# A change to a kernel

A Trainium2 kernel in raw Bass. Each change is traced through the code before it is run; then its result is given, and at the end why.

## The inputs

From the reference program:

~~~python
D_MODEL = 1024
BATCH = 1
SEQ = 512
DEPTH = 2
MLA_HEADS = 8
QK_NOPE_DIM = 64
QK_ROPE_DIM = 32
V_HEAD_DIM = 64
Q_LORA_RANK = 384
KV_LORA_RANK = 256
ROPE_THETA = 10000.0
Q_BLOCK = 128
MLA_WIDTH = MLA_HEADS * V_HEAD_DIM
POOL_WINDOWS = (2, 4, 8, 16)
POOL_GROUP_DIM = 64
POOL_WIDTH = len(POOL_WINDOWS) * POOL_GROUP_DIM
SG_HEADS = 4
SG_HEAD_DIM = 64
SG_WIDTH = SG_HEADS * SG_HEAD_DIM
SG_CHUNK = 128
D_MIX = MLA_WIDTH + POOL_WIDTH + SG_WIDTH
IN_COLS = Q_LORA_RANK + KV_LORA_RANK + QK_ROPE_DIM + POOL_WIDTH + 2 * SG_WIDTH
D_FF = -(-(8 * D_MODEL) // (3 * 256)) * 256
EPS = 1e-6
GRID_W = 64
CTX_LEN = 256
N_EVEN = (DEPTH + 1) // 2
N_ODD = DEPTH // 2
H_A = 4
DK_A = 128
DV_A = 128
H_B = 4
DK_B = 64
DV_B = 128
CONV_W = 3
CHUNK = 32
MIX_W = H_A * DV_A + H_B * DV_B
N_HEADS_C = 8
N_KV_C = 2
GROUP_C = N_HEADS_C // N_KV_C
HEAD_DIM = 128
AXIS_DIM = HEAD_DIM // 2
D_QKV_C = (N_HEADS_C + 2 * N_KV_C) * HEAD_DIM
D_FF_2 = ((8 * D_MODEL // 3 + 255) // 256) * 256
def setup_inputs(seed=0):
    out = dict(first_inputs(seed))
    for name, value in second_inputs(seed + 1).items():
        if name != "x":
            out[name + "_2"] = value
    return out
def setup_inputs(seed=0):
    import zlib
    import numpy as np
    out = dict(_drawn_inputs(seed))
    spreads = {}
    factors = {'q_norm': 8.0,
     'kv_norm': 6.834,
     'norm_g_2': 2.742,
     'hgrn_lb_2': 4.798,
     'ab_out_g_2': 8.0,
     'attn_qk_g_2': 8.0}
    for name, (base, spread) in spreads.items():
        noise = np.random.default_rng([zlib.crc32(name.encode()), seed]).standard_normal(out[name].shape)
        drawn = base * np.exp(spread * noise) if base else spread * noise
        out[name] = __import__('jax').numpy.asarray(drawn.astype(out[name].dtype))
    for name, factor in factors.items():
        out[name] = (out[name] * factor).astype(out[name].dtype)
    return out
~~~

## The kernel

This version passes the check below. Parts that the changes do not touch are left out, as marked.

~~~python
from contextlib import ExitStack, contextmanager
import numpy as np
import concourse.bass as bass
from concourse import mybir
F32 = mybir.dt.float32
F32R = mybir.dt.float32r
I32 = mybir.dt.int32
ALU = mybir.AluOpType
ACT = mybir.ActivationFunctionType
AX = mybir.AxisListType
P = 128
T = 512
TC = 256
D = 1024
KD = D // P
DEPTH = 2
EPS = 1e-6
QL, KVL, ROPE, POOLW, SGW = 384, 256, 32, 256, 256
# ... lines 19 to 29 left out
HA = 4
# ... lines 31 to 34 left out
    def did(self, engine, *names):
        self.n[engine] = self.n.get(engine, 0) + 1
        self.also(engine, *names)
        return 1
# ... lines 39 to 42 left out
    def at(self, engine, name, i=None):
        marks, bodies = self.known
        if not marks:
            return 1
        n, loop = marks[engine, name]
        if loop is None:
            return n
        body, times = bodies[engine, loop]
        return n + (times - 1 if i is None else i) * body
# ... lines 52 to 66 left out
    def turns(self, engine, handle, name, times, done=0):
# ... lines 68 to 75 left out
def tables():
    cols = {}
# ... lines 78 to 86 left out
    col = np.zeros((P, 4))
# ... lines 88 to 93 left out
    row, column = (t // 64).astype(np.float32), (t % 64).astype(np.float32)
# ... lines 95 to 107 left out
    same = s // CHUNK == q // CHUNK
# ... lines 109 to 117 left out
    gates = np.zeros((P, P))
# ... lines 119 to 123 left out
    at, parts = {}, []
    for name, a in cols.items():
        a = np.ascontiguousarray(a, np.float32)
        at[name] = (sum(x.shape[1] for x in parts), a.shape[1])
        parts.append(a)
    return np.concatenate(parts, axis=1), at
def build(nc, a, out, scratch, known):
    tally = Tally(known)
    did, at, now = tally.did, tally.at, tally.now
    ctx = ExitStack()
    with ctx:
# ... lines 135 to 146 left out
        def lay(start, *wanted):
            made = []
            for name, shape, dtype in wanted:
                made.append(place(name, shape, dtype, start))
                start += (size(shape) + 31) // 32 * 32
            return (*made, start)
# ... lines 153 to 157 left out
        sq = keep("sq", [P, 2, T])
        ht = keep("ht", [P, 2, T])
        rstd = keep("rstd", [P, T])
        ncol, eps = keep("ncol", [P, 40]), keep("eps", [P, 1])
        ident, ones = keep("ident", [P, P]), keep("ones", [P, P])
# ... lines 163 to 172 left out
        conv, g_ab, g_qk, gate_b = keep("conv", [P, 3, 4]), keep("g_ab", [P, KD]), keep("g_qk", [P, 2]), keep("gate_b", [16, 1])
        mlast = keep("mlast", [64, 1])
        dec = keep("dec", [P, 2, 4])
        arena = cursor[0]
        pool_inv, trig, stage = lay(arena, ("pool_inv", [P, 2, T], F32), ("trig", [P, T], F32))
        krope, end = lay(stage, ("krope", [P, T], F32))
        ug, vg, end = lay(end, ("ug", [P, 2, T], F32), ("vg", [P, 4, SGW], F32))
        latents = end
        cqH, cqL, ckH, ckL, end = lay(end, ("cqH", [P, 3, T], F32R), ("cqL", [P, 3, T], F32R),
                                      ("ckH", [P, 2, T], F32R), ("ckL", [P, 2, T], F32R))
        latq, latkv, vend = lay(end, ("latq", [P, 3, T], F32), ("latkv", [P, 2, T], F32))
        vtok, _ = lay(end, ("vtok", [P, 4, NH * VD], F32))
        pm, pt0, send = lay(vend, ("pm", [P, 4, T], F32), ("pt0", [P, 4, T], F32))
        pt1, _ = lay(latents, ("pt1", [P, 4, T], F32))
        pt = (pt0, pt1)
        prow, vstage = lay(vend, ("prow", [P, 2, T + 2 * PAD], F32))
        pw, pd, vr, _ = lay(vstage, ("pw", [P, 2, T + 2 * PAD], F32), ("pd", [P, 2, T], F32), ("vr", [P, 16], F32))
        vsq, _ = lay(vstage, ("vsq", [P, 4 * SGW], F32))
        qT, kend = lay(send, ("qT", [P, NH, T], F32))
        kT, end1 = lay(kend, ("kT", [P, NH, T], F32))
        posi, posf, posn, _ = lay(send, ("posi", [P, T], I32), ("posf", [P, T], F32), ("posn", [P, T], F32))
        smx, _ = lay(end1, ("smx", [P, 4, 4], F32))
        FH, FL, silu, _ = lay(stage, ("FH", [P, QUARTERS[0], T], F32R), ("FL", [P, QUARTERS[0], T], F32R), ("silu", [P, 2, T], F32))
        w_s, w_sT, b_s, w_p, sgrow, _ = lay(stage + 76 * 1024, ("w_s", [P, 4, P], F32), ("w_sT", [P, 4, P], F32), ("b_s", [1, 4 * P], F32),
                                            ("w_p", [P, 2, P], F32), ("sgrow", [P, SGW], F32))
        kc, vc, carryA, carryB, lasting = lay(arena, ("kc", [P, 2, TC], F32), ("vc", [P, 2, 2 * P], F32),
                                              ("carryA", [P, 2, HA, P], F32), ("carryB", [P, 2, 2, 2 * P], F32))
        run32, run128, see, hide, place_, gates, lasting2 = lay(
            lasting, ("run32", [P, T], F32), ("run128", [P, T], F32), ("see", [P, 2, P], F32), ("hide", [P, 2, P], F32),
            ("place", [P, 8, P], F32), ("gates", [P, P], F32))
        place_r, _ = lay(lasting2 - size([P, P]) - size([P, 8, P]), ("place_r", [P, 8, P], F32R))
        silu1, _ = lay(arena, ("silu1", [P, 2, T], F32))
        FH1, FL1, ctxend = lay(lasting2, ("FH1", [P, QUARTERS[0], T], F32R), ("FL1", [P, QUARTERS[0], T], F32R))
        cH, cL, ctxT1, _ = lay(lasting2, ("cH", [P, KD, TC], F32R), ("cL", [P, KD, TC], F32R), ("ctxT1", [P, KD, TC], F32))
        ctxin2, _ = lay(lasting2, ("ctxin2", [P, 2, D], F32))
        ctxin, _ = lay(stage + 76 * 1024, ("ctxin", [P, 2, D], F32))
# ... lines 209 to 211 left out
        class Latent:
            def __init__(self):
# ... lines 214 to 216 left out
                fr = lambda name, *shape: (f"t_{name}", [P, *shape], F32R)
                self.qa, self.ga, self.gb, s0, s1, self.va, self.vb, self.qb, self.kb, self.bg, last = lay(
                    lasting2, f("qa", HA, N), f("ga", HA, N), f("gb", HA, N), f("s0", HA, N), f("s1", HA, N), f("va", N // P, 4 * P),
                    f("vb", N // P, HA, P + 4), f("qb", 2, N), f("kb", 2, N), f("bg", N))
                self.s = (s0, s1)
                part = lasting2 + 3 * size([P, HA, N])
                whole = part + 2 * size([P, HA, N])
                self.braw, _ = lay(last, f("braw", HA, N + 2))
# ... lines 225 to 231 stand in the diff
                self.states, logs = [], inner
                for z in range(2):
                    states, logs = lay(logs, f(f"states{z}", TC // CHUNK + 1, P))
# ... lines 235 to 242 stand in the diff
                self.FH, self.FL, e = lay(lasting2, fr("FH", QUARTERS[0], N), fr("FL", QUARTERS[0], N))
                assert e <= part
                self.silu = ht
                self.y2, _ = lay(adaend, f("y2", KD, N))
        class Pass:
            def __init__(self, n, N, start):
                self.n, self.N = n, N
                f = lambda name, *shape: (f"{n}_{name}", [P, *shape], F32)
                fr = lambda name, *shape: (f"{n}_{name}", [P, *shape], F32R)
# ... lines 252 to 254 left out
        class ContextPass:
            def __init__(self):
# ... lines 257 to 259 left out
                fr = lambda name, *shape: (f"c_{name}", [P, *shape], F32R)
# ... lines 261 to 266 left out
                part = ctxend + 3 * size([P, HA, N])
# ... lines 268 to 279 left out
                self.cs, self.st = (cs0, cs1), (self.st0, self.st1)
                self.FH, self.FL, self.silu, e = lay(h_region, fr("FH", QUARTERS[0], N), fr("FL", QUARTERS[0], N), f("silu", 2, N))
                assert e <= h_region + 14 * 1024
                self.y2, _ = lay(PT_.last, f("y2", KD, N))
                self.nH, self.nL, _ = lay(lowest, fr("nH", KD, N), fr("nL", KD, N))
                self.kH, self.kL, e = lay(arena + size([P, 2, TC]) + size([P, 2, 2 * P]), fr("kH", KD, N), fr("kL", KD, N))
                assert e <= lasting2
# ... lines 287 to 292 stand in the diff
        j_y, _ = lay(j_end, ("j_y", [P, KD, T], F32))
        PM = Pass("m", T, lasting)
        xin, _ = lay(latents, ("xin", [P, 4, D], F32))
        xtok, _ = lay(lasting + 28 * 1024, ("xtok", [P, 4, D], F32))
        gdiag, _ = lay(arena, ("gdiag", [P, KD, P], F32))
        G = [ctx.enter_context(nc.psum_tensor(f"G{i}", [P, 512], F32)) for i in range(4)]
        S = [ctx.enter_context(nc.psum_tensor(f"S{i}", [P, 512], F32)) for i in range(2)]
        M = [ctx.enter_context(nc.psum_tensor(f"M{i}", [P, 512], F32)) for i in range(2)]
# ... lines 301 to 303 left out
        pe_done, act_done, dve_done = sem("pe_done"), sem("act_done"), sem("dve_done")
        raw_loaded = [[sem(f"raw_loaded{b}_{part}") for part in range(2)] for b in range(2)]
# ... lines 306 to 330 left out
        for name, n, cols in names:
# ... lines 332 to 368 left out
        UNITS = 4 * HA
# ... lines 370 to 377 left out
        def _(sp):
# ... lines 379 to 390 left out
            def modulation(c):
# ... lines 392 to 399 left out
                rows = a["ada_w_2"][l][KD // 2 * P * (h % 2):KD // 2 * P * (h % 2 + 1), block * 4 * P:block * 4 * P + 4 * P]
# ... lines 401 to 460 left out
            def first_block_weights(l):
# ... lines 462 to 468 left out
                rows = w.rearrange("(k p) m -> p k m", p=P)
# ... lines 470 to 586 left out
        def _(act):
            def here():
                return now("act")
# ... lines 590 to 608 left out
            def root(n, count, width, bank=M[0]):
                if n in ("t.n2", "m.n2", "m.n1"):
                    act.wait_ge(pe_done, at("pe", f"{n}.sq{KD - 1}"))
                    nc.scalar.activation(rstd[0:1, :], M[0][0:1, :], ACT.Copy).then_inc(act_done, did("act", f"{n}.row"))
                act.wait_ge(pe_done, at("pe", f"{n}.sum"))
                if root_before[0]:
                    act.wait_ge(pe_done, at("pe", root_before[0]))
                nc.scalar.activation(bank[:, 0:count], bank[:, 0:count], ACT.Sqrt, bias=eps[:, 0:1], scale=1.0 / width).then_inc(act_done, did("act", f"{n}.root"))
                root_before[0] = f"{n}.bc"
# ... lines 618 to 812 left out
            def context_recurrence():
                ps, N = PC, TC
                ig, lf, mm_, bl, ra, rb, wi, wk, em = (t[0:64, :] for t in ps.rows)
# ... lines 816 to 944 left out
            def latent_columns():
                ps, n = PT_, "t"
                c = first["t.ab"]
                def evict(dst, name, j, bank, func=ACT.Copy, **kw):
                    act.wait_ge(pe_done, at("pe", f"t.{name}{j}"))
                    nc.scalar.activation(dst[:, j, :], bank[:, :], func, **kw).then_inc(act_done, did("act", f"t.{name}{j}"))
# ... lines 951 to 983 left out
                act.wait_ge(pe_done, at("pe", "t.bg"))
                nc.scalar.activation(ps.bg[0:16, :], S[0][0:16, :], ACT.Identity, bias=gate_b[:, 0:1]).then_inc(act_done, did("act", "t.bg"))
                hi(c + 14)
                act.wait_ge(ctx_out, 16)
                for d in range(2):
                    for j in range(HA):
                        act.wait_ge(pe_done, at("pe", f"t.af{d}.{j}"))
# ... lines 991 to 996 stand in the diff
                    for j in range(count):
                        t, bank = first_tile[q] + j, G[(first_unit[q] + j) % 2]
# ... lines 999 to 1007 left out
                        next(between, None)
                for _ in between:
# ... lines 1010 to 1016 stand in the diff
                    else:
                        act.wait_ge(act_done, at("act", f"t.k1.{HA - 1}"))
                    for d in range(2):
                        nc.scalar.activation(ps.logs[:, h % 2, d, :], ps.s[d][:, h, :], ACT.Ln, bias=ones[:, 0:1], scale=lbn[:, d, h:h + 1])\
                            .then_inc(act_done, did("act", f"t.log{h}"))
                def decays(u):
                    e1, e2 = (ht[:, i, u % 2 * TC:u % 2 * TC + TC] for i in range(2))
                    act.wait_ge(dve_done, at("dve", f"t.A{u}.x"))
                    nc.scalar.activation(e2, e1, ACT.Exp, scale=-1.0).then_inc(act_done, did("act", f"t.A{u}.e2"))
                    nc.scalar.activation(ps.steps[:, u % 4, :], ps.steps[:, u % 4, :], ACT.Exp).then_inc(act_done, did("act", f"t.A{u}.step"))
                    act.wait_ge(act_done, at("act", f"t.A{u}.e2"))
                    nc.scalar.activation(e1, e1, ACT.Exp).then_inc(act_done, did("act", f"t.A{u}.e1"))
                def keys(u):
# ... lines 1030 to 1032 left out
                    nc.scalar.activation(rstd[:, 0:TC], G[2][:, 0:TC], ACT.Copy).then_inc(act_done, did("act", f"t.A{u}.kt"))
                logs(0)
                for s in range(-2, UNITS + 2):
                    if 0 <= s < UNITS:
                        keys(s)
                    if s % 4 == 1 and s // 4 + 1 < HA:
                        logs(s // 4 + 1)
                    if s + 2 < UNITS:
# ... lines 1041 to 1065 stand in the diff
                        h, d, p, half, _ = unit(u)
                        act.wait_ge(dve_done, at("dve", f"t.B{u}.x"))
                        if u == 0:
                            act.wait_ge(dve_done, at("dve", "t.colA"))
                        for q in range(2):
# ... lines 1071 to 1090 stand in the diff
                    nc.scalar.activation(hH[:, k, :], ht[:, k % 2, :], ACT.Copy).then_inc(act_done, did("act", f"t.m.H{k}"))
            def key_values():
# ... lines 1093 to 1104 left out
                for g in range(2):
                    act.wait_ge(pe_done, at("pe", "k.k1"))
                    nc.scalar.activation(kc[:, g, :], S[0][:, g * TC:g * TC + TC], ACT.Copy).then_inc(act_done, did("act", f"k.k{g}"))
                hi(c + 3)
                for k in range(TC // P):
                    act.wait_ge(pe_done, at("pe", "k.v1"))
                    nc.scalar.activation(vc[:, k, :], S[1][:, k * 2 * P:k * 2 * P + 2 * P], ACT.Copy).then_inc(act_done, did("act", f"k.v{k}"))
                yield
                act.wait_ge(act_done, at("act", "k.k1"))
                act.wait_ge(dve_done, at("dve", f"k.n1.L{KD - 1}"))
                nc.scalar.activation(sq[:, 0, :], kc[:, :, :].rearrange("p g t -> p (g t)"), ACT.Square).then_inc(act_done, did("act", "k.nk.sq"))
# ... lines 1116 to 1118 left out
            def projected(n, y, N, K, after=()):
                c = first[f"{n}.o"]
                for k in range(K):
                    act.wait_ge(pe_done, at("pe", f"{n}.o{k}"))
                    nc.scalar.activation(y[:, k, :], G[k % 4][:, 0:N], ACT.Copy).then_inc(act_done, did("act", f"{n}.y{k}"))
# ... lines 1124 to 1226 left out
        def _(dve):
            V = nc.vector
            def here():
                return now("dve")
# ... lines 1231 to 1530 left out
                def own(ins, name):
                    return ins.then_inc(dve_done, did("dve", f"c.{name}"))
# ... lines 1533 to 1570 left out
            def context_recurrence():
                ps, N, nsc, nch = PC, TC, PC.sc, PC.ch
                def own(ins, name):
                    return ins.then_inc(dve_done, did("dve", f"c.{name}"))
# ... lines 1575 to 1657 left out
                own(V.tensor_copy(ig, S[0][0:64, 0:N]), "ig")
                own(V.tensor_copy(lf, S[0][64:128, 0:N]), "fr")
# ... lines 1660 to 1664 left out
                own(V.tensor_scalar(em, em, 1.0, None, ALU.add), "onef")
                yield
                dve.wait_ge(act_done, at("act", "c.lnf"))
                own(V.scalar_tensor_tensor(lf, lf, 0.0, em, ALU.min, ALU.subtract), "lf")
# ... lines 1669 to 1675 left out
                own(V.tensor_tensor(ra, ig, bl, ALU.subtract), "ra")
                own(V.tensor_tensor(rb, bl, mrow, ALU.subtract), "rb")
                dve.wait_ge(dve_done, here())
                for d in range(2):
                    r = slice(32 * d, 32 * d + 32)
                    for t in range(nsc):
# ... lines 1682 to 1684 left out
                        end = q * P if d else q * P + P - 1
                        own(V.tensor_scalar(wi[r, cut], rb[r, cut], prev, None, ALU.add), f"wi{d}{t}")
                        own(V.tensor_scalar(wk[r, cut], ra[r, cut], rb[r, end:end + 1], None, ALU.add), "wk")
# ... lines 1688 to 1760 left out
                gates_of = lambda k: ps.ga[:, k, :] if k < HA else ps.gb[:, k - HA, :]
# ... lines 1762 to 1817 left out
            def second_half(ps, x, p, between=iter(())):
# ... lines 1819 to 1822 left out
                if n == "m":
                    added_sums("m.y2")
                    roots("m.y2")
                    for t in range(4):
                        for half in range(2):
# ... lines 1828 to 1830 left out
                            V.scalar_tensor_tensor(o, OUT[t][half][:, :], ncol[:, t:t + 1], o, ALU.mult, ALU.add).then_inc(dve_done, did("dve", f"out.{t}{half}"))
                else:
                    added(n, 2, ps.y2, x, gain(p, 3), N)
            def own(ins, name):
                return ins.then_inc(dve_done, did("dve", f"t.{name}"))
            def latent_columns():
# ... lines 1837 to 1870 left out
                tokens(ps.vb, "bv", 0)
                tokens(ps.vb, "bv", 1)
# ... lines 1873 to 1878 stand in the diff
                    for j in range(count):
                        t, bank = first_tile[q] + j, G[(first_unit[q] + j) % 2]
                        dve.wait_ge(act_done, at("act", f"c.silu{t}"))
                        dve.wait_ge(dve_done, here())
                        up, gate = bank[:, TC:2 * TC], ps.silu[:, t % 2, :]
                        V.tensor_tensor(ps.FH[:, j, :], gate, up, ALU.mult).then_inc(dve_done, did("dve", f"c.FH{t}"))
                        V.tensor_tensor(gate, gate, up, ALU.mult).then_inc(dve_done, did("dve", f"c.hf{t}"))
                        dve.wait_ge(dve_done, here())
                        V.tensor_tensor(ps.FL[:, j, :], gate, ps.FH[:, j, :].bitcast(F32), ALU.subtract).then_inc(dve_done, did("dve", f"c.FL{t}"))
# ... lines 1888 to 1901 left out
            def latent_recurrence():
# ... lines 1903 to 1910 left out
                def decays(u):
                    h, d, p, half, cut = unit(u)
                    b, e1, steps, mids = ps.logs[:, h % 2, d, cut], e1_of(u), ps.steps[:, u % 4, :], ps.mids[:, d, :]
                    way = slice(None, None, -1) if d else slice(None)
# ... lines 1915 to 1963 left out
                for s in range(-2, UNITS + 2):
# ... lines 1965 to 1968 left out
                    if 0 <= s < UNITS:
                        seen_a(s)
                    if s + 2 < UNITS:
                        decays(s + 2)
                    if 0 <= s + 1 < UNITS:
                        decayed(s + 1)
# ... lines 1975 to 2018 stand in the diff
                places = lambda h: slice(64 * (h % 2), 64 * (h % 2) + 64)
                queries = (sq[:, 0, 0:TC], sq[:, 0, TC:2 * TC], sq[:, 1, 0:TC])
                x_of = lambda u: ht[:, 0, u % 2 * TC:u % 2 * TC + TC]
                st_of = lambda u: ht[:, 1, u % 2 * TC:u % 2 * TC + TC]
                def weights_b(u):
                    h, d, p, half, cut = unit(u)
                    rows, x = places(h), x_of(u)
                    dve.wait_ge(pe_done, at("pe", f"t.B{u}.rows"))
# ... lines 2027 to 2040 left out
                def states_b(u):
                    h, d, p, half, _ = unit(u)
                    rows, cs, carry = places(h), ps.cs[u % 2], carryB[:, d, h // 2, 0:P + 1]
# ... lines 2044 to 2051 left out
                def sums_b(u):
                    h, d, p, half, _ = unit(u)
                    bank, dcol, ways = M[u % 2][:, :].rearrange("p (q c) -> p q c", q=2), ps.dcol[:, u % 2, :], ps.ways[:, h % 2, :, :]
# ... lines 2055 to 2062 left out
                    for q in range(2):
                        way = ways[:, 2 * half + q, :]
# ... lines 2065 to 2077 left out
                for s in range(UNITS + 3):
# ... lines 2079 to 2081 left out
                    if 0 <= s - 1 < UNITS:
                        states_b(s - 1)
                    if 0 <= s - 2 < UNITS:
                        sums_b(s - 2)
                    if s < UNITS:
# ... lines 2087 to 2103 stand in the diff
                for k in range(KD):
                    dve.wait_ge(pe_done, at("pe", f"t.hb{k}"))
                    if k >= 2:
                        dve.wait_ge(dve_done, at("dve", f"t.m.L{k - 2}"))
                    own(V.tensor_tensor(ht[:, k % 2, :], gates_of(k), (*G, *S, *M)[k][:, :], ALU.mult), f"h{k}")
# ... lines 2109 to 2111 left out
            def key_values():
# ... lines 2113 to 2124 left out
                dve.wait_ge(act_done, at("act", "k.nk.root"))
                dve.wait_ge(dve_done, here())
                V.reciprocal(ncol[:, 0:4], M[0][:, 0:4]).then_inc(dve_done, did("dve", "k.nk.rec"))
# ... lines 2128 to 2145 left out
            def crossed(i, b):
# ... lines 2147 to 2149 left out
                V.tensor_tensor(ht[:, b, :], G[2 + b][:, :], sin2[:, :], ALU.mult).then_inc(dve_done, did("dve", f"m.rs{g}"))
# ... lines 2151 to 2180 left out
            for s in range(4 * NH + 4):
# ... lines 2182 to 2187 left out
                if s < 4 * NH:
                    dve.wait_ge(pe_done, at("pe", f"m.scM{s}"))
                    dve.wait_ge(dve_done, here())
                    col = jcol[:, s % 4, :]
# ... lines 2192 to 2201 left out
                if 1 <= s <= 4 * NH:
                    q = s - 1
                    col = jcol[:, q % 4, :]
# ... lines 2205 to 2223 left out
        def _(pe):
# ... lines 2225 to 2272 left out
            def column_sums(n, K, cols, bank, col, mark):
                for k in range(K):
                    if k:
                        keep_busy(n, 1)
                    pe.wait_ge(act_done, at("act", mark(k)))
                    for t in range(cols // P):
                        last = mm(bank[:, col + t:col + t + 1], sq[:, k % 2 if K > 1 else col // (cols // P) % 2, t * P:t * P + P], ones[:, 0:1],
                                  start=(k == 0 and t == 0), stop=(k == K - 1 and t == cols // P - 1))
                    last.then_inc(pe_done, did("pe", mark(k)))
# ... lines 2282 to 2304 left out
            def feature_sums(n, K, cols=T):
                keep_busy(n, 8)
                if stats_before[0]:
                    pe.wait_ge(dve_done, at("dve", stats_before[0]))
                if n in ADDED:
                    added_columns(n, K, cols)
                elif n in ROWS:
                    for k in range(K):
                        row_sums(n, k)
                        if n != "m.n2":
                            keep_busy(n, 1)
                        elif k < KD - 1:
                            turned_residual(k)
                    row_columns(n)
                    if n == "m.n2":
                        turned_residual(KD - 1)
                else:
                    column_sums(n, K, cols, M[0], 0, lambda k: f"{n}.sq{k}")
                    tally.also("pe", f"{n}.sum")
                stats_before[0] = f"{n}.rec"
            def spread_roots(n, cols=T):
                keep_busy(n, 2)
                pe.wait_ge(dve_done, at("dve", f"{n}.rec"))
                to_all(M[1][:, 0:cols], 0).then_inc(pe_done, did("pe", f"{n}.bc"))
# ... lines 2329 to 2671 left out
            def context_recurrence():
# ... lines 2673 to 2731 left out
                ra, wk = (t[0:64, :] for t in (ps.rows[4], ps.rows[7]))
# ... lines 2733 to 2859 left out
            def latent_recurrence():
# ... lines 2861 to 2903 left out
                for s in range(-2, UNITS + 2):
                    if 0 <= s - 1 < UNITS:
                        pairs_a(s - 1)
                    if 0 <= s - 2 < UNITS:
                        out_a(s - 2)
                    if 0 <= s < UNITS:
# ... lines 2910 to 2930 stand in the diff
                def rows_b(u):
                    h, d, p, half, cut = unit(u)
                    rows, to_rows = places(h), place_r[:, 4 * d + h, :]
                    if u:
                        pe.wait_ge(dve_done, at("dve", f"t.B{u - 1}.st"))
                    else:
                        pe.wait_ge(dve_done, at("dve", "t.colE"))
# ... lines 2938 to 2942 left out
                    last.then_inc(pe_done, did("pe", f"t.B{u}.rows"))
                def pairs_b(u):
                    h, d, p, half, _ = unit(u)
                    rows = places(h)
                    pe.wait_ge(dve_done, at("dve", f"t.B{u}.kw"))
# ... lines 2948 to 2952 left out
                def out_b(u):
                    h, d, p, half, _ = unit(u)
                    rows, st, qw, cs = places(h), pieces(ht[:, 1, :], u), queries[u % 3], ps.cs[u % 2]
                    pe.wait_ge(dve_done, at("dve", f"t.B{u}.c"))
                    pe.wait_ge(dve_done, at("dve", f"t.B{u}.st"))
                    if u >= 2:
                        pe.wait_ge(dve_done, at("dve", f"t.B{u - 2}.way"))
# ... lines 2960 to 2965 left out
                def turned_b(u):
# ... lines 2967 to 2969 left out
                    pe.wait_ge(dve_done, at("dve", f"t.B{u}.way"))
# ... lines 2971 to 2973 left out
                    for q in range(2):
                        o = p * TC + q * P
# ... lines 2976 to 2981 stand in the diff
                        out_b(s - 2)
                    if 0 <= s - 3 < UNITS:
                        turned_b(s - 3)
# ... lines 2985 to 2994 stand in the diff
                for k, bank in enumerate((*G, *S, *M)):
                    to_all(bank[:, :], k * 4).then_inc(pe_done, did("pe", f"t.hb{k}"))
                tally.also("pe", "t.h.bc")
            def key_values():
# ... lines 2999 to 3019 left out
                pe.wait_ge(act_done, at("act", "k.nk.sq"))
# ... lines 3021 to 3026 left out
                pe.wait_ge(dve_done, at("dve", "k.nk.rec"))
# ... lines 3028 to 3061 left out
            def final_sums():
                pe.wait_ge(dve_done, at("dve", f"c.h{KD - 1}"))
                feature_sums("fin", KD)
# ... lines 3065 to 3071 stand in the diff
            second_half(PT_, key_values())
# ... lines 3073 to 3084 left out
            def head_roots(i):
                pe.wait_ge(dve_done, at("dve", f"m.p{i}.rec"))
# ... lines 3087 to 3214 left out
    table, at = tables()
# ... lines 3216 to 3225 left out
    _, known = program(({}, {}))
# ... lines 3227 to 3229 left out
~~~

## The check

Each version is built for the chip and then run in the instruction-level simulator with its race detector on. The run must end, and the outputs must be finite and agree with the reference within bounds. A version can fail by a data race, a semaphore race, a deadlock, NaN or inf, wrong values, a read of memory that it has not written, or a refusal by the build. The simulator fills memory that was never written with NaN and refuses most reads of bytes that still belong to an earlier tile. The race detector takes semaphore waits and drains, with what follows from them, as order. Queue order serves between TensorE's matmuls and transposes, except in the row-tile case below; on another engine it does not order a compute instruction's write after an earlier compute instruction's read, whatever the distance. It also counts as data races, when nothing orders them, two engines on one PSUM bank and 32-partition quadrant, reads included; two matmuls from different row tiles of one tiling mode into one bank and quadrant; and two Pool instructions in which different Q7 cores both read or both write the same 16 partitions, the cores being counted from each operand's start partition. A wait on an engine's compute instruction covers its earlier compute instructions. Most reads of SBUF or PSUM bytes last written under another tensor's name are refused, padding included.

## Change 1, to the kernel above

~~~diff
--- before.py
+++ after.py
@@ -225,7 +225,6 @@
                 self.ob, _ = lay(whole, f("ob", HA, N))
                 self.y, _ = lay(whole, f("y", KD, N))
                 self.last, self.part = last, part
-                *self.rows, _ = lay(part, *[f(x, N) for x in ("ig", "lf", "m", "bl", "ra", "rb", "wi", "wk")])
                 row = size([P, N])
                 self.both = [lay(part + k * row, fr(x, N))[0] for k, x in ((0, "rb_both"), (1, "wi_both"))]
                 inner = h_region + 14 * 1024
@@ -235,8 +234,8 @@
                     self.states.append(states)
                 self.logs, self.mids, self.steps, e = lay(logs, f("logs", 2, 2, N), f("mids", 2, N // CHUNK + 2), f("steps", 4, TC // CHUNK))
                 assert e <= h_region + 2 * size([P, KD, T]), (e, h_region)
-                self.em, self.colA, self.colW, self.colE, self.ktb, self.kw, cs0, cs1, self.dcol, self.ways, e = lay(
-                    inner, f("em", N), f("colA", N // P, 64), f("colW", N // P, 64), f("colE", N // P, 64), f("ktb", 2, N), f("kw", 2, 64),
+                self.colA, self.colW, self.colE, self.ktb, self.kw, cs0, cs1, self.dcol, self.ways, e = lay(
+                    inner, f("colA", N // P, 64), f("colW", N // P, 64), f("colE", N // P, 64), f("ktb", 2, N), f("kw", 2, 64),
                     f("cs0", 2, P + 4), f("cs1", 2, P + 4), f("dcol", 2, 2), f("both", 2, N // P, P))
                 assert e <= h_region + 2 * size([P, KD, T]), (e, h_region)
                 self.cs = (cs0, cs1)
@@ -287,6 +286,11 @@
         PT_ = Latent()
         PC = ContextPass()
         ctxT, _ = lay(PT_.part, ("ctxT", [P, KD, TC], F32))
+        ra_wk, rb_em, _ = lay(arena, ("ra_wk", [P, T], F32), ("rb_em", [P, T], F32))
+        held = {"ra": ra_wk[0:64, :], "wk": ra_wk[64:128, :], "rb": rb_em[0:64, :], "em": rb_em[64:128, :], "wi": PT_.bg[0:64, :],
+                "ig": ht[0:64, 0, :], "lf": ht[0:64, 1, :], "e": sq[0:64, 0, :], "bl": sq[0:64, 1, :], "m": rstd[0:64, :]}
+        HEAD_SLOTS = {0: 0, 1: 1, 2: 2, 3: 3, 7: 4, 11: 5, 15: 6}
+        HEAD_COLS = 160
         j_kl, j_vl, j_qc, j_pm, j_ptj, cos2, sin2, swap2, jcol, j_end = lay(
             lasting, ("kl", [P, 2, T], F32), ("vl", [P, 4, 2 * P], F32), ("qc", [P, NH, T], F32), ("pj", [P, 4, T + TC], F32),
             ("ptj", [P, 2, T + TC], F32), ("cos2", [P, T], F32), ("sin2", [P, T], F32), ("swap2", [P, P], F32), ("jcol", [P, 4, 8], F32))
@@ -991,6 +995,19 @@
                         nc.scalar.activation(ps.s[d][:, j, :], G[j][:, :], ACT.Sigmoid, scale=-1.0).then_inc(act_done, did("act", f"t.k{d}.{j}"))
                         if j % 2:
                             hi(c + 15 + 2 * d + j // 2)
+                        if d == 0 and j == 1:
+                            act.wait_ge(dve_done, at("dve", "t.fr"))
+                            nc.scalar.activation(held["e"], held["lf"], ACT.Abs).then_inc(act_done, did("act", "t.abs"))
+                            act.wait_ge(act_done, here())
+                            nc.scalar.activation(held["e"], held["e"], ACT.Exp, scale=-1.0).then_inc(act_done, did("act", "t.expf"))
+                        if d == 0 and j == 3:
+                            act.wait_ge(dve_done, at("dve", "t.onef"))
+                            nc.scalar.activation(held["e"], held["e"], ACT.Ln).then_inc(act_done, did("act", "t.lnf"))
+                        if d == 1 and j == 3:
+                            act.wait_ge(dve_done, at("dve", "t.wk"))
+                            nc.scalar.activation(held["wk"], held["wk"], ACT.Exp).then_inc(act_done, did("act", "t.wk"))
+                            nc.scalar.activation(held["em"], held["m"], ACT.Exp, scale=-1.0).then_inc(act_done, did("act", "t.em"))
+                            nc.scalar.activation(held["wi"], held["wi"], ACT.Exp).then_inc(act_done, did("act", "t.wi"))
             def context_feed_forward(between):
                 ps = PC
                 for q, count in enumerate(QUARTERS):
@@ -1010,7 +1027,6 @@
                     pass
             def latent_recurrence():
                 ps = PT_
-                lf, mrow, wi, wk, em = (t[0:64, :] for t in (ps.rows[1], ps.rows[2], ps.rows[6], ps.rows[7], ps.em))
                 def logs(h):
                     if h >= 2:
                         act.wait_ge(dve_done, at("dve", f"t.A{4 * h - 5}.x"))
@@ -1041,25 +1057,12 @@
                         decays(s + 2)
                     if s < UNITS + 1:
                         yield
-                for k, bank in enumerate((S[1], M[0])):
+                for k, bank in enumerate((M[0], M[1])):
                     act.wait_ge(pe_done, at("pe", f"t.ktb{k}"))
                     nc.scalar.activation(ps.ktb[:, k, :], bank[:, :], ACT.Copy).then_inc(act_done, did("act", f"t.ktb{k}"))
-                act.wait_ge(dve_done, at("dve", "t.fr"))
-                nc.scalar.activation(em, lf, ACT.Abs).then_inc(act_done, did("act", "t.abs"))
-                act.wait_ge(act_done, here())
-                nc.scalar.activation(em, em, ACT.Exp, scale=-1.0).then_inc(act_done, did("act", "t.expf"))
-                yield
-                act.wait_ge(dve_done, at("dve", "t.onef"))
-                nc.scalar.activation(em, em, ACT.Ln).then_inc(act_done, did("act", "t.lnf"))
-                yield
-                act.wait_ge(dve_done, at("dve", "t.wk"))
-                nc.scalar.activation(wk, wk, ACT.Exp).then_inc(act_done, did("act", "t.wk"))
-                nc.scalar.activation(em, mrow, ACT.Exp, scale=-1.0).then_inc(act_done, did("act", "t.em"))
-                nc.scalar.activation(wi, wi, ACT.Exp).then_inc(act_done, did("act", "t.wi"))
-                act.wait_ge(act_done, here())
-                for name, dst, src in zip(("rb", "wi"), ps.both, (ps.rows[5][0:64, :], wi)):
-                    nc.scalar.activation(dst[0:64, :], src, ACT.Copy).then_inc(act_done, did("act", f"t.{name}.H"))
-                yield
+                act.wait_ge(pe_done, at("pe", f"t.A{UNITS - 1}.o"))
+                for name, dst in zip(("rb", "wi"), ps.both):
+                    nc.scalar.activation(dst[0:64, :], held[name], ACT.Copy).then_inc(act_done, did("act", f"t.{name}.H"))
                 yield
                 for u in range(UNITS + 3):
                     if u < UNITS:
@@ -1071,20 +1074,22 @@
                             t = ht[:, 0, u % 2 * TC + q * P:u % 2 * TC + q * P + P]
                             nc.scalar.activation(t, t, ACT.Exp, bias=ps.colA[:, 2 * half + q, 32 * d + h:32 * d + h + 1])\
                                 .then_inc(act_done, did("act", f"t.B{u}.e{q}"))
+                    if u in HEAD_SLOTS:
+                        head_square(HEAD_SLOTS[u])
                     yield
+            def head_square(k):
+                act.wait_ge(dve_done, at("dve", f"t.B{4 * (k - HA) + 3}.o" if k >= HA else f"t.A{UNITS - 1}.o"))
+                if k:
+                    act.wait_ge(pe_done, at("pe", f"t.hs{k - 1}"))
+                o = PT_.qa[:, k, :] if k < HA else PT_.ob[:, k - HA, :]
+                nc.scalar.activation(rstd[:, :], o, ACT.Square).then_inc(act_done, did("act", f"t.hs{k}"))
             def latent_heads():
                 ps, N, nsc = PT_, T, PT_.sc
-                for k in range(KD):
-                    o = ps.qa[:, k, :] if k < HA else ps.ob[:, k - HA, :]
-                    if k >= 2:
-                        act.wait_ge(pe_done, at("pe", f"t.hs{k - 2}"))
-                    else:
-                        act.wait_ge(dve_done, at("dve", f"t.B{UNITS - 1}.o"))
-                    nc.scalar.activation(sq[:, k % 2, :], o, ACT.Square).then_inc(act_done, did("act", f"t.hs{k}"))
+                head_square(KD - 1)
                 act.wait_ge(pe_done, at("pe", f"c.up{FT - 1}"))
                 act.dma_start(xT[:, :, :].rearrange("p k t -> p (k t)"), scratch[0]).then_inc(x_back, 16)
                 act.dma_start(ctxT[:, :, :].rearrange("p k t -> p (k t)"), scratch[1]).then_inc(ctx_back, 16)
-                root("t.h", KD * nsc, P, G[0])
+                root("t.h", KD * nsc, P, S[0][:, HEAD_COLS:HEAD_COLS + KD * nsc])
                 stats_before[0] = "t.h.sum"
                 for k in range(KD):
                     act.wait_ge(dve_done, at("dve", f"t.h{k}"))
@@ -1873,6 +1878,40 @@
                 for j in range(2):
                     dve.wait_ge(act_done, at("act", f"t.bqk{j}"))
                     own(V.tensor_scalar(ps.qb[:, j, :], ps.qb[:, j, :], DKB ** -0.5, None, ALU.mult), f"qs{j}")
+                gate_rows()
+            def gate_rows():
+                N, nsc = T, PT_.sc
+                ig, lf, e, mrow, bl, ra, rb, wi, wk = (held[x] for x in ("ig", "lf", "e", "m", "bl", "ra", "rb", "wi", "wk"))
+                dve.wait_ge(pe_done, at("pe", "t.gates"))
+                dve.wait_ge(dve_done, here())
+                own(V.tensor_copy(ig, S[0][0:64, :]), "ig")
+                own(V.tensor_copy(lf, S[0][64:128, :]), "fr")
+                dve.wait_ge(act_done, at("act", "t.expf"))
+                own(V.tensor_scalar(e, e, 1.0, None, ALU.add), "onef")
+                dve.wait_ge(act_done, at("act", "t.lnf"))
+                own(V.scalar_tensor_tensor(lf, lf, 0.0, e, ALU.min, ALU.subtract), "lf")
+                dve.wait_ge(dve_done, here())
+                for d in range(2):
+                    r = slice(32 * d, 32 * d + 32)
+                    way = slice(None, None, -1) if d else slice(None)
+                    own(V.tensor_tensor_scan(out=mrow[r, way], data0=lf[r, way], data1=ig[r, way], initial=mlast[r, 0:1], op0=ALU.add, op1=ALU.max), f"m{d}")
+                    own(V.tensor_tensor_scan(out=bl[r, way], data0=run128[r, 0:N], data1=lf[r, way], initial=0.0, op0=ALU.mult, op1=ALU.add), f"bl{d}")
+                dve.wait_ge(dve_done, here())
+                own(V.tensor_tensor(ra, ig, bl, ALU.subtract), "ra")
+                own(V.tensor_tensor(rb, bl, mrow, ALU.subtract), "rb")
+                dve.wait_ge(dve_done, here())
+                for d in range(2):
+                    r = slice(32 * d, 32 * d + 32)
+                    for t in range(nsc):
+                        q = nsc - 1 - t if d else t
+                        cut = slice(q * P, q * P + P)
+                        if t:
+                            prev = mrow[r, (q + 1) * P:(q + 1) * P + 1] if d else mrow[r, q * P - 1:q * P]
+                        else:
+                            prev = mlast[r, 0:1]
+                        end = q * P if d else q * P + P - 1
+                        own(V.tensor_scalar(wi[r, cut], rb[r, cut], prev, None, ALU.add), f"wi{d}{t}")
+                        own(V.tensor_scalar(wk[r, cut], ra[r, cut], rb[r, end:end + 1], None, ALU.add), "wk")
             def context_feed_forward(between):
                 ps, total = PC, PC.y2
                 for q, count in enumerate(QUARTERS):
@@ -1975,44 +2014,9 @@
                     if s < UNITS + 1:
                         yield
                 N, nsc = T, PT_.sc
-                ig, lf, mrow, bl, ra, rb, wi, wk = (t[0:64, :] for t in ps.rows)
-                em = ps.em[0:64, :]
-                dve.wait_ge(pe_done, at("pe", "t.gates"))
-                dve.wait_ge(dve_done, here())
-                own(V.tensor_copy(ig, S[0][0:64, :]), "ig")
-                own(V.tensor_copy(lf, S[0][64:128, :]), "fr")
-                yield
-                dve.wait_ge(act_done, at("act", "t.expf"))
-                own(V.tensor_scalar(em, em, 1.0, None, ALU.add), "onef")
-                dve.wait_ge(act_done, at("act", "t.lnf"))
-                own(V.scalar_tensor_tensor(lf, lf, 0.0, em, ALU.min, ALU.subtract), "lf")
-                dve.wait_ge(dve_done, here())
-                for d in range(2):
-                    r = slice(32 * d, 32 * d + 32)
-                    way = slice(None, None, -1) if d else slice(None)
-                    own(V.tensor_tensor_scan(out=mrow[r, way], data0=lf[r, way], data1=ig[r, way], initial=mlast[r, 0:1], op0=ALU.add, op1=ALU.max), f"m{d}")
-                    own(V.tensor_tensor_scan(out=bl[r, way], data0=run128[r, 0:N], data1=lf[r, way], initial=0.0, op0=ALU.mult, op1=ALU.add), f"bl{d}")
-                yield
-                dve.wait_ge(dve_done, here())
-                own(V.tensor_tensor(ra, ig, bl, ALU.subtract), "ra")
-                own(V.tensor_tensor(rb, bl, mrow, ALU.subtract), "rb")
-                dve.wait_ge(dve_done, here())
-                for d in range(2):
-                    r = slice(32 * d, 32 * d + 32)
-                    for t in range(nsc):
-                        q = nsc - 1 - t if d else t
-                        cut = slice(q * P, q * P + P)
-                        if t:
-                            prev = mrow[r, (q + 1) * P:(q + 1) * P + 1] if d else mrow[r, q * P - 1:q * P]
-                        else:
-                            prev = mlast[r, 0:1]
-                        end = q * P if d else q * P + P - 1
-                        own(V.tensor_scalar(wi[r, cut], rb[r, cut], prev, None, ALU.add), f"wi{d}{t}")
-                        own(V.tensor_scalar(wk[r, cut], ra[r, cut], rb[r, end:end + 1], None, ALU.add), "wk")
-                yield
-                for name, dst, src in zip(("rb", "wi"), ps.both, (rb, wi)):
+                for name, dst in zip(("rb", "wi"), ps.both):
                     dve.wait_ge(act_done, at("act", f"t.{name}.H"))
-                    own(V.tensor_tensor(dst[64:128, :], src, dst[0:64, :].bitcast(F32), ALU.subtract), f"{name}.L")
+                    own(V.tensor_tensor(dst[64:128, :], held[name], dst[0:64, :].bitcast(F32), ALU.subtract), f"{name}.L")
                 dve.wait_ge(pe_done, at("pe", "t.cols"))
                 for name, dst, src in (("colA", ps.colA, S[0][:, 0:TC]), ("colW", ps.colW, S[0][:, TC:2 * TC]), ("colE", ps.colE, S[1][:, 0:TC])):
                     own(V.tensor_copy(dst[:, :, :].rearrange("p q c -> p (q c)"), src), name)
@@ -2087,17 +2091,21 @@
                         kept_b(s)
                     if 0 <= s - 3 < UNITS:
                         out_b(s - 3)
+                    if s in HEAD_SLOTS:
+                        head_gate(HEAD_SLOTS[s])
                     yield
+            def head_gate(k):
+                gate = PT_.ga[:, k, :] if k < HA else PT_.gb[:, k - HA, :]
+                o = PT_.qa[:, k, :] if k < HA else PT_.ob[:, k - HA, :]
+                dve.wait_ge(dve_done, here())
+                own(V.scalar_tensor_tensor(gate, o, g_ab[:, k:k + 1], gate, ALU.mult, ALU.mult), f"hg{k}")
             def latent_heads():
                 ps, N, nsc = PT_, T, PT_.sc
                 gates_of = lambda k: ps.ga[:, k, :] if k < HA else ps.gb[:, k - HA, :]
-                dve.wait_ge(dve_done, here())
-                for k in range(KD):
-                    o = ps.qa[:, k, :] if k < HA else ps.ob[:, k - HA, :]
-                    own(V.scalar_tensor_tensor(gates_of(k), o, g_ab[:, k:k + 1], gates_of(k), ALU.mult, ALU.mult), f"hg{k}")
+                head_gate(KD - 1)
                 dve.wait_ge(act_done, at("act", "t.h.root"))
                 dve.wait_ge(dve_done, here())
-                own(V.reciprocal(ncol[:, 0:KD * nsc], G[0][:, 0:KD * nsc]), "h.rec")
+                own(V.reciprocal(ncol[:, 0:KD * nsc], S[0][:, HEAD_COLS:HEAD_COLS + KD * nsc]), "h.rec")
                 def rest(k):
                     dve.wait_ge(act_done, at("act", f"t.m.H{k}"))
                     own(V.tensor_tensor(hL[:, k, :], ht[:, k % 2, :], hH[:, k, :].bitcast(F32), ALU.subtract), f"m.L{k}")
@@ -2910,21 +2918,15 @@
                         inside_a(s)
                     if s < UNITS + 1:
                         yield
-                pe.wait_ge(act_done, at("act", "t.bg"))
-                mm(S[0][:, :], gates[0:16, :], ps.bg[0:16, :], start=True, stop=True).then_inc(pe_done, did("pe", "t.gates"))
-                for k, bank in enumerate((S[1], M[0])):
+                pe.wait_ge(dve_done, at("dve", f"t.A{UNITS - 1}.s"))
+                for bank, col, name, r in ((S[0], 0, "ra", 0), (S[0], TC, "wk", 64), (S[1], 0, "em", 64)):
+                    for q in range(4):
+                        last = nc.tensor.transpose(bank[:, col + q * 64:col + q * 64 + 64], held[name][:, q * P:q * P + P], ident[r:r + 64, r:r + 64])
+                last.then_inc(pe_done, did("pe", "t.cols"))
+                for k, bank in enumerate((M[0], M[1])):
                     for q in range(4):
                         last = nc.tensor.transpose(bank[:, q * P:q * P + P], ps.kb[:, k, q * P:q * P + P], ident[:, :])
                     last.then_inc(pe_done, did("pe", f"t.ktb{k}"))
-                yield
-                yield
-                yield
-                ra, wk, em = (t[0:64, :] for t in (ps.rows[4], ps.rows[7], ps.em))
-                pe.wait_ge(act_done, at("act", "t.em"))
-                for bank, col, src in ((S[0], 0, ra), (S[0], TC, wk), (S[1], 0, em)):
-                    for q in range(4):
-                        last = nc.tensor.transpose(bank[:, col + q * 64:col + q * 64 + 64], src[:, q * P:q * P + P], ident[0:64, 0:64])
-                last.then_inc(pe_done, did("pe", "t.cols"))
                 yield
                 queries = (sq[:, 0, 0:TC], sq[:, 0, TC:2 * TC], sq[:, 1, 0:TC])
                 places = lambda h: slice(64 * (h % 2), 64 * (h % 2) + 64)
@@ -2976,6 +2978,8 @@
                         last = nc.tensor.transpose(S[1][:, o:o + P], ps.ways[:, h % 2, 2 * half + q, :], ident[:, :])
                     last.then_inc(pe_done, did("pe", f"t.B{u}.turned"))
                 for s in range(UNITS + 3):
+                    if s - 1 in HEAD_SLOTS:
+                        head_sum(HEAD_SLOTS[s - 1], f"t.B{s - 2}.c" if s >= 2 else None)
                     if 0 <= s - 1 < UNITS:
                         pairs_b(s - 1)
                     if 0 <= s - 2 < UNITS:
@@ -2985,10 +2989,20 @@
                     if s < UNITS:
                         rows_b(s)
                     yield
+            def head_sum(k, read):
+                if read:
+                    pe.wait_ge(dve_done, at("dve", read))
+                pe.wait_ge(act_done, at("act", f"t.hs{k}"))
+                for t in range(4):
+                    o = HEAD_COLS + 4 * k + t
+                    last = mm(S[0][:, o:o + 1], rstd[:, t * P:t * P + P], ones[:, 0:1], start=True, stop=True)
+                last.then_inc(pe_done, did("pe", f"t.hs{k}"))
+            def gate_product():
+                pe.wait_ge(act_done, at("act", "t.bg"))
+                mm(S[0][:, :], gates[0:16, :], PT_.bg[0:16, :], start=True, stop=True).then_inc(pe_done, did("pe", "t.gates"))
             def latent_heads():
                 pe.wait_ge(dve_done, at("dve", f"t.B{UNITS - 1}.o"))
-                for k in range(KD):
-                    column_sums("t.h", 1, T, G[0], k * 4, lambda _: f"t.hs{k}")
+                head_sum(KD - 1, f"t.B{UNITS - 1}.c")
                 tally.also("pe", "t.h.sum")
                 stats_before[0] = "t.h.rec"
                 pe.wait_ge(dve_done, at("dve", "t.h.rec"))
@@ -3065,7 +3079,7 @@
             project_out("c", TC, ((3, final_sums), (5, lambda: spread_roots("fin")), (7, context_again)))
             stats("t.n1", KD)
             columns(PT_, hH, hL, "t.n1", (), ((2, lambda: feature_sums("c.y1", KD, TC)), (3, lambda: spread_roots("c.y1", TC)),
-                                              (5, lambda: feature_sums("c.n2", KD, TC)), (6, lambda: spread_roots("c.n2", TC))))
+                                              (5, lambda: feature_sums("c.n2", KD, TC)), (6, lambda: spread_roots("c.n2", TC)), (13, gate_product)))
             context_feed_forward(latent_recurrence())
             latent_heads()
             project_out("t", T, ((2, lambda: feature_sums("c.y2", KD, TC)), (4, lambda: spread_roots("c.y2", TC))))
~~~

### Trace

1. Hunks in order.
 - Latent drops `self.rows` and `em`, so `colA` and later buffers move down by one [P,N] row.
 - `held` names new homes: `ra_wk` and `rb_em` at `arena`, parts of `ht`, `sq` and `rstd`, and `PT_.bg[0:64]`. HEAD_SLOTS and HEAD_COLS=160 are added.
 - ACT `latent_columns` gets abs/exp, ln and the three exps inside the `t.k{d}.{j}` loop.
 - ACT recurrence: `ktb` is read from M[0], M[1]; the gate-row steps leave; `t.rb.H` and `t.wi.H` wait for `t.A15.o`.
 - ACT `head_square` writes `rstd`; the root moves to S[0] columns 160..191.
 - DVE `gate_rows` moves to the end of `latent_columns`; `head_gate` runs in slots.
 - PE: the `t.cols` transposes take sources at partitions 0 and 64; `ktb` goes to M banks; `head_sum` and `gate_product` are new.
 - The `columns` call gets `(13, gate_product)`.

2. Layout. `ra_wk` and `rb_em` are 2048 bytes each, 4096 in all from `arena`. `kc` [P,2,256] and `vc` [P,2,256] are 2048 each, so `carryA` begins exactly at 4096 and is untouched. `kc` and `vc` are written by `key_values`, which runs inside `second_half(PT_, ...)`, after `latent_heads`. The new rows are dead by then: `held["rb"]` is last read by `t.rb.L`. Other users of these bytes (`pool_inv`, `silu1`, `gdiag`) have their uses left out. The deleted `em` row only shrinks the inner area, so no space fault arises.

3. Who writes each held row before its first read? `ig` and `lf` come from S[0] after `t.gates`. `e` comes from `ACT.Abs` after `t.fr`. `m` and `bl` come from the scans, `ra` and `rb` after `dve.wait_ge(dve_done, here())`, `wi` and `wk` after another such wait. `em` is written by ACT from `m`. All partitions 0:64 (or 64:128) are covered by d=0,1 with 32 rows each and t=0..3 with 128 columns each. Nothing is read unwritten.

4. Does writing `wi` into `bg` destroy the matmul's operand? The matmul reads `PT_.bg[0:16, :]` and increments `t.gates`; DVE waits on `t.gates` before its first gate instruction. The write comes after the read, closed.

5. Does ACT deadlock with DVE? ACT at d=0, j=1 waits for `t.fr`, which needs `t.gates`, which needs ACT `t.bg`; `t.bg` is issued before the loop. At d=0, j=3 ACT waits for `t.onef`, which needs `t.expf`, already issued. At d=1, j=3 it waits for `t.wk`, which needs `t.lnf`. The order runs forward. Whether callback 13 comes after the `t.bg` projection on PE depends on `columns`, which is left out.

6. Is `rstd` overwritten while `m` is still wanted? `t.em` reads `rstd[0:64]` on ACT; `keys(0)` writes `rstd[:,0:TC]`. At s=-2 `decays(0)` waits on `act_done` for `t.A0.e2`, an ACT instruction after `t.em`, and that covers `t.em`. DVE's reads of `m` precede `t.wk`, which ACT waited on. Closed by those two waits.

7. Do the ACT and DVE operands fit? `wk[r, cut]` has output partitions 64..95 or 96..127 and inputs `ra[r]` and scalar `rb[r]` in the same quadrant as each other. Two-input instructions all start at matching partitions: `ig` and `bl`, `bl` and `m`, `lf` and `e`. No mixed-quadrant pair is formed.

8. The transposes:
`for bank, col, name, r in ((S[0], 0, "ra", 0), (S[0], TC, "wk", 64), (S[1], 0, "em", 64)):`
`nc.tensor.transpose(bank[:, col + q * 64:...], held[name][:, q * P:q * P + P], ident[r:r + 64, r:r + 64])`.
 - q=0..3 with `ra`: input partitions 0..63, identity rows 0..63, output S[0] columns 0..255, partitions 0..127.
 - q=0..3 with `wk`: input partitions 64..127, identity rows 64..127, output S[0] columns 256..511, partitions 0..127.
 - `em`: partitions 64..127, S[1] only.
The operands agree in their start partition, so each is legal alone.

9. Is queue order enough between the fourth `ra` transpose and the first `wk` transpose? The contraction is 64 rows in both, so the tiling mode is the same, 64 rows by 128 columns, but the row tile is 0 for one and 64 for the other. Both write S[0], all four quadrants. Only `last.then_inc(pe_done, did("pe", "t.cols"))` follows the whole nest; no wait stands between the two names. The Trainium skill's PSUM page states that different row tiles cannot access one PSUM bank at the same time and that software must synchronise them, a collision being raised otherwise. Disjoint columns do not help, since a bank and quadrant is the unit. The old code took all three sources from `t[0:64, :]` with `ident[0:64, 0:64]`, one row tile, where queue order served. The check counts the new pair as a data race, on every schedule.

10. Head sums. `head_sum(0, None)` at s=1 waits for `t.hs0`; ACT's `head_square(0)` waited for `t.A15.o`. The columns of S[0] were read by DVE before `t.colE`, on which `rows_b(0)` waited. Later trips, for example s=8, k=4, wait for `t.B6.c`. These contractions are over 128 rows, another tiling mode. `rstd` rewrites wait for `t.hs{k-1}`.

11. Head slots. k=4 at slot 7 waits for `t.B3.o`; k=6 at slot 15 waits for `t.B11.o`; k=7 comes last after `t.B15.o`. Columns 160+4k..163+4k end at 191, and the root and reciprocal read 32 columns from 160. Indices agree.

12. Weighing. The values and gate-row ordering appear sound; the left-out parts leave small doubts about M banks and callback 13. The certain fault is step 9: neighbouring transposes from row tiles 0 and 64 into bank S[0] with nothing ordering them. The forecast is a data race, met at `t.cols`.

Verdict before the run: it fails with a data race (chance of passing: 7 in 100).

### Result

The version failed with a data race.

~~~text
PsumBankConflict: PSUM bank conflict (core 0): PE WRITE(S0) and the earlier PE WRITE(S0) both use PSUM bank 4, partitions 0-31, and nothing orders them: the earlier instruction is PE instruction #8852 and engine PE is only synchronized with PE instructions through #8802. PSUM collision: two Tensor Engine matmuls from different row tiles (stationary operands at SBUF partitions 0 and 64, tiling mode 64x128) write the same PSUM bank quadrant (partitions 0-127 and 0-127) without ordering. The PE array runs different row tiles of one tiling mode concurrently; on trn2 this is NRT error 1004 (PSUM_COLLISION) at 4 or more fp32 columns per matmul and silently wrong sums at 1-2 columns.
Prior Instruction I-23334 :  PE Matmult out=[dt.float32@S0_set+192:[[512, 128], [1, 64]]] in=[dt.float32@ident_63_set:[[128, 64], [1, 64]], dt.float32@ra_wk_223_set+384:[[512, 64], [1, 128]]] start_tensor_calc=True stop_tensor_calc=True is_transpose=True tile_size=(64, 128) tile_position=(0, 0) 
Current Instruction I-23335 :  PE Matmult out=[dt.float32@S0_set+256:[[512, 128], [1, 64]]] in=[dt.float32@ident_63_set+8256:[[128, 64], [1, 64]], dt.float32@ra_wk_223_set+32768:[[512, 64], [1, 128]]] start_tensor_calc=True stop_tensor_calc=True is_transpose=True tile_size=(64, 128) tile_position=(64, 0) 
~~~

## Trying a fix

Step 9 of the trace found this fault. PE #8852 is the fourth `ra` transpose, tile (0, 0), at `S0+192`; I-23335 is the first `wk` transpose, tile (64, 0), at `S0+256`. A completion wait is needed between them, since PE is synchronised only through #8802.

~~~diff
--- before.py
+++ after.py
@@ -2923,4 +2923,7 @@
                     for q in range(4):
                         last = nc.tensor.transpose(bank[:, col + q * 64:col + q * 64 + 64], held[name][:, q * P:q * P + P], ident[r:r + 64, r:r + 64])
+                    if name == "ra":
+                        last.then_inc(pe_done, did("pe", "t.cols.ra"))
+                        pe.wait_ge(pe_done, at("pe", "t.cols.ra"))
                 last.then_inc(pe_done, did("pe", "t.cols"))
                 for k, bank in enumerate((M[0], M[1])):
~~~

The wait covers all four `ra` transposes before tile (64, 0) first writes `S[0]`. `wk` and `em` share row tile 64, and `rows_b(0)` waits for `t.colE` before later work. One increment is added and recorded by `did`, so `at` recounts later marks. The producer is issued before its wait, so there is no cycle. The remaining risk is a hidden fault around the moved `ktb` banks, the shared rows or callback 13, whose neighbouring lines are left out. Chance of passing: 77 in 100.

The patched version passed the check.

The run confirms that the order supplied between the two row tiles is enough for the check; the patched version was not run on a chip. The patch cures the fault. It forbids the overlap of the `ra` and `wk` transposes, which was the fault itself, and keeps the whole change. "A completion wait is needed between them" is too strong: writing the two row tiles to different PSUM banks would also remove the conflict. The hidden faults that the forecast feared, partly in left-out lines, did not show.

## Why change 1 failed

The deciding rule is that two matmuls from different row tiles of one tiling mode may not write one PSUM bank and quadrant without order between them. It comes from the check's rules and the Trainium skill's PSUM page. Before the change, all three sources came from partitions 0-63 with `ident[0:64, 0:64]`, one row tile, where queue order served.

A chip would be harmed: the Trainium skill's PSUM page and the message give error 1004 for such writes at 4 or more fp32 columns, and these write 64 each (not run).

The trace in hindsight. The forecast before the first run was right, and step 9 decided it. Steps 7 and 8 hold for the start partitions on which it rests.

Step 5 left callback 13 to `columns`, which is left out, and step 12 left a doubt about the M banks. The patched version passed with those lines unchanged, so the check met no failure there.

To carry over. When TensorE operands are repacked onto other partitions, compute each instruction's row tile from its start partition, and check that no two instructions from different row tiles of one tiling mode, neighbours or not, write the same PSUM bank and quadrant without a wait or an explicit drain that orders them.
